# A change to a kernel

A Trainium2 kernel in raw Bass. Each change is traced through the code before it is run; then its result is given, and at the end why.

## The inputs

From the reference program:

~~~python
D_MODEL = 2048
BATCH = 1
SEQ = 256
DEPTH = 1
HEAD_DIM = 128
N_MIX_HEADS = D_MODEL // HEAD_DIM
NSA_HEADS = N_MIX_HEADS // 2
NSA_KV_GROUPS = 2
NSA_HPG = NSA_HEADS // NSA_KV_GROUPS
NSA_CMP_STRIDE = 16
NSA_CMP_LEN = 2 * NSA_CMP_STRIDE
NSA_SEL_BLOCK = 64
NSA_TOPN = 16
NSA_WINDOW = 512
NSA_FORCE_BONUS = 1.0e4
MOBA_HEADS = N_MIX_HEADS - NSA_HEADS
MOBA_BLOCK = 256
MOBA_TOPK = 3
Q_BLK = 64
MEM_LEN = 256
XA_HEADS = 4
XA_DIM = 128
PEER_HEADS = 8
PEER_NKEYS = 128
PEER_NEXPERTS = PEER_NKEYS * PEER_NKEYS
PEER_QDIM = 256
PEER_TOPK = 16
PEER_TOK_BLK = 128
DN_ALPHA = (2 * DEPTH) ** 0.25
DN_BETA = (8 * DEPTH) ** -0.25
LN_EPS = 1e-5
NSA_Q_COLS = NSA_HEADS * HEAD_DIM
NSA_KV_COLS = NSA_KV_GROUPS * HEAD_DIM
NSA_GATE_COLS = NSA_HEADS * 3
MOBA_COLS = MOBA_HEADS * HEAD_DIM
IN_SPLITS = [NSA_Q_COLS] + [NSA_KV_COLS] * 6 + [NSA_GATE_COLS] + [MOBA_COLS] * 3
IN_COLS = sum(IN_SPLITS)
kernel_name = 'nsa_moba_peer_deepnorm_hybrid'
def setup_inputs(seed: int = 0) -> dict:
    key = jax.random.key(seed)
    ks = jax.random.split(key, 24)
    nrm = lambda k, shape, s: jax.random.normal(k, shape, jnp.float32) * s
    L = DEPTH
    return {
        'x': nrm(ks[0], (BATCH, SEQ, D_MODEL), 1.0),
        'mem': nrm(ks[1], (BATCH, MEM_LEN, D_MODEL), 1.0),
        'w_in': nrm(ks[2], (L, D_MODEL, IN_COLS), D_MODEL ** -0.5),
        'cmp_pe_k': nrm(ks[3], (L, NSA_CMP_LEN, HEAD_DIM), 0.1),
        'cmp_w1_k': nrm(ks[4], (L, NSA_CMP_LEN, HEAD_DIM, HEAD_DIM), (NSA_CMP_LEN * HEAD_DIM) ** -0.5),
        'cmp_w2_k': nrm(ks[5], (L, HEAD_DIM, HEAD_DIM), HEAD_DIM ** -0.5),
        'cmp_pe_v': nrm(ks[6], (L, NSA_CMP_LEN, HEAD_DIM), 0.1),
        'cmp_w1_v': nrm(ks[7], (L, NSA_CMP_LEN, HEAD_DIM, HEAD_DIM), (NSA_CMP_LEN * HEAD_DIM) ** -0.5),
        'cmp_w2_v': nrm(ks[8], (L, HEAD_DIM, HEAD_DIM), HEAD_DIM ** -0.5),
        'w_out': nrm(ks[9], (L, NSA_Q_COLS + MOBA_COLS, D_MODEL), DN_BETA * (NSA_Q_COLS + MOBA_COLS) ** -0.5),
        'ln1_g': 1.0 + nrm(ks[10], (L, D_MODEL), 0.01),
        'ln1_b': nrm(ks[11], (L, D_MODEL), 0.01),
        'xa_wq': nrm(ks[12], (L, D_MODEL, XA_HEADS * XA_DIM), D_MODEL ** -0.5),
        'xa_wkv': nrm(ks[13], (L, D_MODEL, 2 * XA_HEADS * XA_DIM), D_MODEL ** -0.5),
        'xa_wo': nrm(ks[14], (L, XA_HEADS * XA_DIM, D_MODEL), DN_BETA * (XA_HEADS * XA_DIM) ** -0.5),
        'ln2_g': 1.0 + nrm(ks[15], (L, D_MODEL), 0.01),
        'ln2_b': nrm(ks[16], (L, D_MODEL), 0.01),
        'peer_wq': nrm(ks[17], (L, D_MODEL, PEER_HEADS * PEER_QDIM), D_MODEL ** -0.5),
        'peer_subkeys': nrm(ks[18], (L, PEER_HEADS, 2, PEER_NKEYS, PEER_QDIM // 2), (PEER_QDIM // 2) ** -0.5),
        'peer_u': nrm(ks[19], (L, PEER_NEXPERTS, D_MODEL), D_MODEL ** -0.5),
        'peer_v': nrm(ks[20], (L, PEER_NEXPERTS, D_MODEL), DN_BETA),
        'ln3_g': 1.0 + nrm(ks[21], (L, D_MODEL), 0.01),
        'ln3_b': nrm(ks[22], (L, D_MODEL), 0.01),
    }
def setup_inputs(seed=0):
    import zlib
    import numpy as np
    out = dict(_drawn_inputs(seed))
    spreads = {}
    factors = {'cmp_pe_k': 7.832, 'ln3_g': 5.529, 'ln3_b': 5.651}
    for name, (base, spread) in spreads.items():
        noise = np.random.default_rng([zlib.crc32(name.encode()), seed]).standard_normal(out[name].shape)
        drawn = base * np.exp(spread * noise) if base else spread * noise
        out[name] = __import__('jax').numpy.asarray(drawn.astype(out[name].dtype))
    for name, factor in factors.items():
        out[name] = (out[name] * factor).astype(out[name].dtype)
    return out
~~~

## The kernel

This version passes the check below. Parts that the changes do not touch are left out, as marked.

~~~python
from contextlib import ExitStack
import concourse.bass as bass
from concourse import mybir
F32 = mybir.dt.float32
F32R = mybir.dt.float32r
U32 = mybir.dt.uint32
ALU = mybir.AluOpType
ACT = mybir.ActivationFunctionType
AX_X = mybir.AxisListType.X
P = 128
T = 256
TT = T // P
D = 2048
KO = D // P
# ... lines 15 to 18 left out
N_CMP = T // CMP_STRIDE - 1
# ... lines 20 to 30 left out
S_V = 17
S_MQK = 29
S_WOUT = 45
S_XK = 61
S_XV = 65
S_XQ = 69
S_XO = 73
S_PQ = 77
S_U0 = 93
CHUNKS = 128
S_V0 = S_U0 + CHUNKS
N_SLOTS = S_V0 + CHUNKS
R = 4
# ... lines 44 to 58 stand in the diff
A_X = 4
A_MIX = A_X + 4
A_MEM = A_MIX + 4
A_H1 = A_MEM + 8
A_XO = A_H1 + XA_H
A_H2 = A_XO + 8
W1K_AT, W1V_AT = 5, 14
W_LO, W_PAIR, W_TWICE, W_COLS = 256, 384, 448, 512
UNITS = 24
DEEP = 3
HALF = CHUNKS // 2
RU = 6
RAW = 5
RH = 3
RW = 4
GROWS_AT = (16, 28)
GROWS_AFTER = (11, 22)
KEPT = 3
ENDING = CHUNKS - KEPT
QUAD = 4
# ... lines 79 to 102 stand in the diff
    return min(DENSE_Q, ((k - CHOICE_S + 1) * KO - 1) // STEPS + 1)
def chunks_ahead(n):
    return CHOICE_S + n * STEPS // KO
def v_places():
    places, uses, held = [], [0] * (RAW + len(GROWS_AT)), {}
    for u in range(CHUNKS):
        if u % RU < RAW:
            held[u % RU] = u - CHUNKS
            uses[u % RU] += 1
    for c in range(CHUNKS):
        grown = [RAW + i for i, at in enumerate(GROWS_AT) if c >= at]
        free = [b for b in grown if b not in held]
        b = free[0] if free else min(list(range(RAW)) + grown, key=held.get)
# ... lines 116 to 120 left out
class Steps:
    def __init__(self, eng, sem):
        self.eng, self.sem, self.n = eng, sem, 0
    def done(self, ins):
        ins.then_inc(self.sem, 1)
        self.n += 1
    def settle(self):
        self.eng.wait_ge(self.sem, self.n)
def build(nc, a):
    with ExitStack() as ctx:
        def sb(name, shape, dt=F32, c=ctx):
            return c.enter_context(nc.sbuf_tensor(name, shape, dt))
        def sem(name):
            return ctx.enter_context(nc.semaphore(name))
        bank = [ctx.enter_context(nc.psum_tensor(f"bank{i}", [P, 512], F32)) for i in range(8)]
        with ExitStack() as c0:
# ... lines 137 to 139 left out
            act_split = sb("act_split", [P, KO, 2, T], F32R, c0)
        with ExitStack() as c0:
            slots = sb("slots", [P, RU, 2048], c=c0)
            w_front = sb("w_front", [P, HALF, ND], c=c0)
            rows = sb("rows", [P, BUFS, D], c=c0)
            hrow = sb("hrow", [P, D], c=c0)
# ... lines 146 to 154 left out
        ident = sb("ident", [P, P])
# ... lines 156 to 159 left out
        with ExitStack() as c0:
            act_raw = sb("act_raw", [P, KO, T], c=c0)
        with ExitStack() as c0:
            CW = T + 16
            cmpT = sb("cmpT", [P, 4, CW], F32, c0)
            hidT = sb("hidT", [P, 2, 32], F32, c0)
            pe_raw = sb("pe_raw", [P, 2, CMP_LEN], F32, c0)
            w2 = sb("w2", [P, 2, P], F32, c0)
            quarters = sb("quarters", [P, 2, P], F32, c0)
            join = sb("join", [P, 32], F32, c0)
        with ExitStack() as c0:
            heads = sb("heads", [P, KO, T], c=c0)
        with ExitStack() as c0:
# ... lines 173 to 181 stand in the diff
        hres = sb("hres", [P, TT, D])
        with ExitStack() as c1:
            with ExitStack() as c2:
                sb("below_w1", [P, 12, T], c=c2)
                w1 = sb("w1", [P, 2, 2048], c=c2)
            qkT = sb("qkT", [P, 28, T], c=c1)
            vN = sb("vN", [P, TT, 1536], c=c1)
            dist = sb("dist", [P, 384], c=c1)
            distc = sb("distc", [P, TT, NSA_H, 16], c=c1)
            maskc = sb("maskc", [P, TT, NSA_H, 16], c=c1)
            pT = sb("pT", [P, 2, 384], c=c1)
            zc = sb("zc", [P, TT, NSA_H, 16], c=c1)
            pc = sb("pc", [P, TT, NSA_H, 16], c=c1)
# ... lines 195 to 210 left out
        with ExitStack() as c1:
            mem_raw = sb("mem_raw", [P, KO, T], c=c1)
            with ExitStack() as c2:
                pq_first = sb("pq_first", [P, 2, 2048], F32R, c2)
            with ExitStack() as c2:
# ... lines 216 to 225 left out
                eixf = sb("eixf", [P, PAIRS], c=c2)
                eix = sb("eix", [P, PAIRS], U32, c2)
# ... lines 228 to 236 left out
            xr = sb("xr", [P, XA_H, 2], c=c1)
            gb = sb("gb", [P, 2, D], c=c1)
        with ExitStack() as c2:
            sb("below_cross", [P, 15008], c=c2)
            bcross = sb("bcross", [P, 2, T], c=c2)
        with ExitStack() as c2:
            high_c = sb("high_c", [P, 2048], F32R, c2)
        h2T = sb("h2T", [P, KO, NU])
        iota_row = sb("iota_row", [P, P])
        eidx = sb("eidx", [P, GATHERS], U32)
        eidx_b = sb("eidx_b", [P, FIRST], U32)
        bpair = sb("bpair", [P, FIRST])
        gpair = sb("gpair", [P, GATHERS])
# ... lines 250 to 256 stand in the diff
        actT_hi, actT_lo = act_split[:, :, 0, :], act_split[:, :, 1, :]
        SQUARES = [P, PEER_H, TOPK, TOPK]
        def weights(k):
            return (w_front if k < HALF else w_back)[:, k % HALF, :]
        def raw_slot(c):
            b, _, n = PLACES[c]
            if b < RAW:
                return slots[:, b, :], x_part[b], n + 1
            return grown[:, b - RAW, :], grown_landed[b - RAW], n + 1
        def split(c):
            b = PLACES[c][0]
            lo = low_slots[:, b, :] if b < RAW else low_grown[:, b - RAW, :]
            return (high_a[:], high_b[:], high_c[:])[c % RH], lo
# ... lines 270 to 366 left out
        hrow_landed = sem("hrow_landed")
        eix_ready = sem("eix_ready")
        eidx_landed = sem("eidx_landed")
        gpair_landed = sem("gpair_landed")
        row_landed = [sem(f"row_landed{i}") for i in range(BUFS)]
        row_used = sem("row_used")
        wpair_gelu = sem("wpair_gelu")
        weights_psum = sem("weights_psum")
        bpair_gelu = sem("bpair_gelu")
        finished_ready = sem("finished_ready")
        weighted_ready = sem("weighted_ready")
# ... lines 378 to 380 left out
        hdram = nc.dram_tensor("h2_rows", (P, TT, D), F32, kind="Internal").ap()
        block = ctx.enter_context(nc.Block())
        @block.sync
        def _(sp):
# ... lines 385 to 406 left out
            for u in range(CHUNKS):
# ... lines 408 to 412 left out
            for c in range(CHUNKS):
# ... lines 414 to 416 left out
                elif before < 0:
                    sp.wait_ge(u_done, CHUNKS + before + 1)
# ... lines 419 to 422 left out
            for n, t in enumerate((1, 0)):
# ... lines 424 to 429 left out
        def _(pool):
            st = Steps(pool, pool_step)
            st.done(pool.memset(ident[:], 0.0))
# ... lines 433 to 438 left out
            st.done(pool.affine_select(out=ident[:], in_=ident[:], compare_op=ALU.not_equal, fill=1.0, base=0,
# ... lines 440 to 448 left out
            for h in range(NSA_H):
                pool.tensor_scalar(distc[:, :, h, :], distc[:, :, h, :], SLOPES[2 * h], None, ALU.mult).then_inc(consts, 1)
# ... lines 451 to 453 left out
            for u in range(UNITS):
                pool.wait_ge(r_ready, u + 1)
                for t, (c0, c1) in enumerate(((0, P), (P, 384))):
                    pool.tensor_scalar(z[:, u % DEEP, c0:c1], z[:, u % DEEP, c0:c1], rr[:, u % DEEP, t:t + 1], None,
                                       ALU.mult).then_inc(p_ready, 1)
            pool.wait_ge(act_lo, A_MIX)
            pool.dma_start(hres[:], a["x"]).then_inc(res_landed, 16)
            pool.dma_start(mem_raw[:], a["memT"]).then_inc(mem_landed, 16)
            for k in range(2):
                if k:
                    pool.wait_ge(ln_ready, 8)
                for j, name in enumerate((f"ln{k + 1}_g", f"ln{k + 1}_b")):
                    pool.dma_start(gb[:, j, :], a[name].partition_broadcast(P)).then_inc(gb_landed, 16)
            pool.wait_ge(ln_ready, 16)
            pool.wait_ge(slots_done, S_PQ + 1)
            pool.dma_start(subk[:], a["subkT"]).then_inc(subk_landed, 16)
            pool.iota(iota_row[:], [[1, P]], base=0, channel_multiplier=0, allow_small_or_imprecise_dtypes=True).then_inc(consts, 1)
# ... lines 471 to 487 stand in the diff
                if n == 2 * BUFS:
                    pool.wait_ge(pick_ready, TT)
                    for half in range(2):
# ... lines 491 to 499 stand in the diff
                    for half in range(2):
                        pool.dma_start(hrow[half * NS:(half + 1) * NS, :], hdram[NS:P, 1, :]).then_inc(hrow_landed, 16)
                if n == FIRST + 2 * GATHERS - 12:
                    pool.wait_ge(w_ready, HALF)
                    pool.dma_start(hend[:], hdram).then_inc(hend_landed, 16)
                    for j, name in enumerate(("ln3_g", "ln3_b")):
                        pool.dma_start(gb3[:, j, :], a[name].partition_broadcast(P)).then_inc(gb_landed, 16)
                table, k = (a["peer_u"], n - FIRST) if n < FIRST + GATHERS else (a["peer_v"], n - FIRST - GATHERS)
                pool.indirect_dma_start(rows[:, n % BUFS, :], None, table,
                                        bass.IndirectOffsetOnAxis(ap=eidx[:, k:k + 1], axis=0)).then_inc(row_landed[n % BUFS], 16)
        @block.tensor
        def _(pe):
            PASSES = ((0, 0), (0, 1), (1, 0))
            ring = (ring_hi, ring_lo)
            act = (actT_hi, actT_lo)
            def block_slot(s, n, lap=None, fresh=None, tiles=(0, KO)):
                if tiles[0] == 0 and s > 1:
                    pe.wait_ge(lo_ready, s + 1 if lap is None else lap + (s + 1))
                for k in range(*tiles):
# ... lines 519 to 528 left out
                    last = pe.matmul(bank[n % 2][:, 0:T], lo[:, k * P:(k + 1) * P], actT_hi[:, k, :], start=False,
                                     stop=(k == KO - 1), skip_group_check=True)
                if tiles[1] == KO:
                    last.then_inc(slots_done, 1)
            def row_slot(s, q, nq, outs, fresh=None):
# ... lines 534 to 537 left out
                for t in range(TT):
                    for j in range(4):
                        k = 4 * q + j
                        for n, (x, w) in enumerate(PASSES):
# ... lines 542 to 585 left out
            for t in range(TT):
                last = pe.transpose(bank[7][:, t * P:(t + 1) * P], gateT[:, t * P:(t + 1) * P], ident[:])
# ... lines 588 to 609 left out
            for t in range(TT):
                last = pe.transpose(bank[7][:, t * P:(t + 1) * P], pc[:, t].rearrange("p h n -> p (h n)"), ident[:])
# ... lines 612 to 618 left out
            def turn(u):
# ... lines 620 to 622 left out
                for i in range(3):
                    last = pe.transpose(bank[6 + u % 2][:, i * P:(i + 1) * P], z[:, u % DEEP, i * P:(i + 1) * P], ident[:])
# ... lines 625 to 676 left out
            def turn_residual(kq, banks, ready):
                pe.wait_ge(ln_ready, ready)
                for t in range(TT):
                    for i in range(4):
                        k = 4 * kq + i
                        last = pe.transpose(bank[banks[t]][:, i * P:(i + 1) * P], hres[:, t, k * P:(k + 1) * P], ident[:])
# ... lines 683 to 690 left out
            def turn_weights(h):
# ... lines 692 to 694 left out
                for kb in range(2):
                    for t in range(TT):
                        c = kb * T + t * P
                        last = pe.transpose(bank[6 + h % 2][:, c:c + P], xp[:, h, t * T + kb * P:t * T + kb * P + P], ident[:])
# ... lines 699 to 725 left out
            for t in range(TT):
                for j in range(NQ):
# ... lines 728 to 730 left out
                    for i in range(4):
                        for n, (x, w) in enumerate(PASSES):
# ... lines 733 to 736 left out
            def turn_half(t, q):
# ... lines 738 to 741 left out
                for i in range(4):
                    k = 4 * q + i
                    last = pe.transpose(bank[PQ_BANKS[t][q]][:, i * P:(i + 1) * P], hres[:, t, k * P:(k + 1) * P], ident[:])
                last.then_inc(ht_done, 1)
            def half_slot(t, q):
# ... lines 747 to 752 left out
                tokens = slice(t * P, (t + 1) * P)
                for k in range(4 * q, 4 * q + 4):
                    pe.matmul(out[:].rearrange("p (c t) -> p c t", c=2)[:, :, tokens], hi[:, k * P:(k + 1) * P],
                              act_split[:, k, :, tokens], start=(t == 0 and k == 0), stop=False, skip_group_check=True)
                    last = pe.matmul(out[:, tokens], lo[:, k * P:(k + 1) * P], actT_hi[:, k, tokens], start=False,
                                     stop=(k == KO - 1), skip_group_check=True)
# ... lines 759 to 781 left out
            def unit(k, tiles=(0, KO)):
                if tiles[0] == 0:
                    pe.wait_ge(tb_out, N_U + k - 1)
                    pe.wait_ge(x_part[k % RU], 16 * (k // RU + 1))
                for ko in range(*tiles):
                    last = pe.matmul(bank[(N_U + k) % 2][:, 0:NU], slots[:, k % RU, ko * P:(ko + 1) * P], h2T[:, ko, :],
                                     start=(ko == 0), stop=(ko == KO - 1))
                if tiles[1] == KO:
                    last.then_inc(u_done, 1)
            def quad(n):
                pe.wait_ge(oh1_ready, n + 1)
                pe.wait_ge(oh2_ready, n + 1)
                if n >= 4:
                    if n - 4 < DENSE_Q:
# ... lines 796 to 801 left out
                last.then_inc(g_mm, 1)
            for k in range(CHOICE_S - 1):
                unit(k)
            for t in range(TT):
                pe.wait_ge(pick_ready, t + 1)
                for c in range(3):
                    last = pe.transpose(bank[2 + t][:, c * P:(c + 1) * P], pick[:, t, c].rearrange("p h k -> p (h k)"), ident[:])
                last.then_inc(idx_psum, 1)
            unit(CHOICE_S - 1)
            for n in range(DENSE_Q):
                quad(n)
                for step in range(n * STEPS, (n + 1) * STEPS):
                    unit(CHOICE_S + step // KO, (step % KO, step % KO + 1))
# ... lines 815 to 822 stand in the diff
            def rest_products(c, j, first, final):
                hi, lo = split(c)
                cols = slice(j * 512, (j + 1) * 512)
                rest = bank[C_BANK + j]
                pe.matmul(rest[:, :], w_split[:, c % RW, W_PAIR:W_PAIR + P], hi[:, cols], start=first, stop=False,
                          skip_group_check=True)
                return pe.matmul(rest[0:NS, :], w_split[:, c % RW, P:ND], lo[:, cols], start=False, stop=final,
                                 skip_group_check=True)
            def whole_products(c, j, first, final):
                hi, lo = split(c)
                cols = slice(j * 512, (j + 1) * 512)
                whole = bank[V_BANKS[j]]
                pe.matmul(whole[:, :], w_split[:, c % RW, 0:P], hi[:, cols], start=first, stop=False, skip_group_check=True)
                pe.matmul(whole[:, :], w_split[:, c % RW, W_LO:W_LO + P], hi[:, cols], start=False, stop=False,
                          skip_group_check=True)
                return pe.matmul(whole[:, :], w_split[:, c % RW, 0:P], lo[:, cols], start=False, stop=final,
# ... lines 839 to 841 left out
            for c in range(ENDING):
                pe.wait_ge(w_ready, c + 1)
                pe.wait_ge(split_lo, c + 1)
                for j in range(NQ):
                    if c == 0 and j == 2:
                        pe.wait_ge(tb_out, N_U + CHUNKS)
# ... lines 848 to 850 left out
            def folded(j):
                pe.wait_ge(c_out, j + 1)
                cols = slice(j * 512, (j + 1) * 512)
                pe.matmul(bank[C_BANK + j][:, :], fold[:, NS:NS + P], hrow[:, cols], start=True, stop=False)
                pe.matmul(bank[C_BANK + j][:, :], fold[:, 0:P], accC[:, cols], start=False, stop=True).then_inc(back_ready, 1)
            for c in range(ENDING, CHUNKS):
                pe.wait_ge(w_ready, c + 1)
                pe.wait_ge(split_lo, c + 1)
            for j in range(NQ):
                for c in range(ENDING, CHUNKS):
                    last = rest_products(c, j, False, c == CHUNKS - 1)
                last.then_inc(rest_done, 1)
            pe.wait_ge(row_used, FIRST + 2 * GATHERS)
            for j in range(NQ):
                folded(j)
            for j in range(NQ):
                for c in range(ENDING, CHUNKS):
                    last = whole_products(c, j, False, c == CHUNKS - 1)
                last.then_inc(v_bank, 1)
        @block.scalar
        def _(act):
# ... lines 872 to 890 left out
            def block_cross(s, n, scale=None):
# ... lines 892 to 894 left out
                if scale is None:
                    ins = act.copy(bcross[:, n % 2, :], bank[n % 2][:, T:2 * T])
                else:
                    ins = act.mul(bcross[:, n % 2, :], bank[n % 2][:, T:2 * T], scale)
                ins.then_inc(block_half, 1)
# ... lines 900 to 951 left out
            def exponentials(u):
                act.wait_ge(nm_ready, u + 1)
                for t, (c0, c1) in enumerate(((0, P), (P, 384))):
# ... lines 955 to 1052 left out
            def turned_whole(t, q):
                n = (P, NU - P)[t]
# ... lines 1055 to 1073 left out
            def gelu(k):
# ... lines 1075 to 1077 left out
                if n:
                    if k - TEMPS >= CHOICE_S:
                        act.wait_ge(chunk_out, k - TEMPS - CHOICE_S + 1)
                    ins = act.activation(ga[:, k % TEMPS, 0:n], out[:, 0:n], ACT.Gelu_apprx_tanh)
                if n < NU:
                    ins = act.activation(weights(k)[:, n:NU], out[:, n:NU], ACT.Gelu_apprx_tanh)
                ins.then_inc(tb_out, 1)
            for k in range(CHOICE_S):
                gelu(k)
                if k == CHOICE_S - 4:
                    for t in (1, 0):
                        act.wait_ge(tv_ready, TT - t)
                        act.activation(pick[:, t, 2], tv[:, t], ACT.Exp).then_inc(te_done, 1)
                if k == CHOICE_S - 2:
                    act.wait_ge(spilled, 16)
                    for t in range(TT):
                        act.wait_ge(idx_psum, t + 1)
                        act.copy(idxT[:, :, t * P:(t + 1) * P],
                                 bank[2 + t][:, 0:384].rearrange("p (c t) -> p c t", c=3)).then_inc(idx_out, 1)
            def quad_copy(n):
                act.wait_ge(g_mm, n + 1)
                d = chunks_ahead(n) if n < DENSE_Q else 0
                t4 = slice(n * QUAD, (n + 1) * QUAD)
# ... lines 1101 to 1107 stand in the diff
                for k in range(chunks_ahead(n), chunks_ahead(n + 1)):
                    gelu(k)
            def split_high(m):
                tile, landing, count = raw_slot(m)
                act.wait_ge(landing, 16 * count)
                if m == 0:
                    act.wait_ge(g_mm, QUADS)
                elif m < RH:
                    act.wait_ge(u_done, (0, CHUNKS - 2, CHUNKS)[m])
                else:
                    act.wait_ge(split_used, m - RH + 1)
                act.copy(split(m)[0], tile).then_inc(split_hi, 1)
            def w_high(c):
                if c >= RW:
                    act.wait_ge(split_used, c - RW + 1)
                act.copy(w_split[:, c % RW, W_TWICE:W_TWICE + NS], weights(c)[:, P:ND])
                act.copy(w_split[:, c % RW, 0:ND], weights(c)).then_inc(w_hi, 1)
            for k in range(QUADS_S, CHUNKS):
                if k == BGELU_AT:
                    act.wait_ge(row_used, FIRST)
                    act.activation(bpair[:], bpair[:], ACT.Gelu_apprx_tanh).then_inc(bpair_gelu, 1)
                if FINISH_AT <= k < FINISH_AT + QUADS - DENSE_Q:
                    quad_copy(DENSE_Q + k - FINISH_AT)
                gelu(k)
                if k == CHUNKS - 5:
                    act.wait_ge(quad_out, DENSE_Q)
                    for c in range(RH):
                        w_high(c)
                if k == CHUNKS - 2:
# ... lines 1137 to 1139 left out
            act.wait_ge(chunk_out, CHUNKS - CHOICE_S)
            for m in range(CHUNKS - RH):
                w_high(m + RH)
                split_high(m + RH)
                if m == WGELU_AT:
                    act.wait_ge(row_used, WGELU_ROW)
# ... lines 1146 to 1152 left out
        def _(dve):
# ... lines 1154 to 1162 left out
            def block_sum(n, dst, scale=1.0):
                dve.wait_ge(block_half, n + 1)
                dve.scalar_tensor_tensor(out=dst, in0=bank[n % 2][:, 0:T], scalar=scale, in1=bcross[:, n % 2, :], op0=ALU.mult,
                                         op1=ALU.add).then_inc(tb_out, 1)
# ... lines 1167 to 1184 left out
            dve.tensor_reduce(join[:], ident[:].rearrange("p (j n) -> p n j", j=4), AX_X, ALU.add).then_inc(join_ready, 1)
# ... lines 1186 to 1188 left out
            def blocks_sum(kv):
                dve.wait_ge(const_landed, 32)
                for g in range(GROUPS):
                    src = cmpT[:, 2 * kv + g, 0:CW]
                    windows = bass.AP(src.tensor, src.offset, [src.ap[0], [1, CMP_LEN], [CMP_STRIDE, 16]])
                    ins = dve.tensor_tensor(blocks[:, :, 16 * g:16 * g + 16], windows,
                                            pe_raw[:, kv, :].unsqueeze(2).broadcast_to([P, CMP_LEN, 16]), ALU.add)
                    st.done(ins)
# ... lines 1197 to 1210 left out
            for s in range(S_GATE, S_V + 5):
                low(s + AHEAD)
                if s == S_GATE:
# ... lines 1214 to 1217 left out
                    for h in range(NSA_H):
                        g = h // (NSA_H // GROUPS)
                        ins = dve.tensor_copy(hid_m[:, h, 16 * h:16 * h + N_CMP], hidT[:, 1, 16 * g:16 * g + N_CMP])
                    ins.then_inc(hidm_ready, 1)
            dve.wait_ge(gate_exp, 1)
            gflat = gates[:].rearrange("p t h b -> p (t h b)")
            st.done(dve.tensor_scalar(gflat, gflat, 1.0, None, ALU.add))
# ... lines 1225 to 1228 left out
            st.done(dve.tensor_tensor(zc[:].rearrange("p t h n -> p (t h n)"), bank[6][:, 0:256],
                                      distc[:].rearrange("p t h n -> p (t h n)"), ALU.add))
# ... lines 1231 to 1233 left out
            wide = lambda ap: th(ap).unsqueeze(2).broadcast_to([P, TT * NSA_H, 16])
            st.done(dve.tensor_reduce(th(mc), thn(zc), AX_X, ALU.max))
# ... lines 1236 to 1239 left out
            st.done(dve.tensor_tensor(thn(pc), thn(pc), thn(maskc), ALU.mult))
            st.settle()
            st.done(dve.tensor_reduce(th(dc), thn(pc), AX_X, ALU.add))
# ... lines 1243 to 1247 left out
            st.done(dve.tensor_tensor(th(mc), th(dc), gates[:, :, :, 0].rearrange("p t h -> p (t h)"), ALU.mult))
            st.settle()
            st.done(dve.tensor_tensor(thn(pc), thn(pc), wide(mc), ALU.mult))
# ... lines 1251 to 1255 left out
            def biased(u):
# ... lines 1257 to 1261 left out
                dve.scalar_tensor_tensor(out=z[:, u % DEEP, :], in0=dist[:], scalar=slope, in1=bank[4 + u % 2][:, 0:384],
                                         op0=ALU.mult, op1=ALU.add).then_inc(z_done, 1)
                dve.wait_ge(z_done, u + 1)
                for t, (c0, c1) in enumerate(((0, P), (P, 384))):
                    ins = dve.tensor_reduce(nm[:, u % DEEP, t:t + 1], z[:, u % DEEP, c0:c1], AX_X, ALU.max, negate=True)
                ins.then_inc(nm_ready, 1)
            def normed(u):
# ... lines 1269 to 1272 left out
                ins = dve.reciprocal(rr[:, u % DEEP, :], rs[:, u % DEEP, :])
                if h < NSA_H:
                    st.done(ins)
                    st.settle()
                    ins = dve.tensor_tensor(rr[:, u % DEEP, :], rr[:, u % DEEP, :], gates[:, :, h, 1 + u % 3], ALU.mult)
                ins.then_inc(r_ready, 1)
# ... lines 1279 to 1295 left out
            def add_rows(s, bank0, j, scale, nb, stat):
                for t in range(TT):
                    h = hres[:, t, j * 512:(j + 1) * 512]
                    dve.scalar_tensor_tensor(out=h, in0=h, scalar=scale, in1=bank[bank0 + t][:, :], op0=ALU.mult,
                                             op1=ALU.add).then_inc(dve_nb, 1)
# ... lines 1301 to 1304 left out
            def norm(gains, n, meanwhile=()):
# ... lines 1306 to 1310 left out
                st.done(dve.tensor_scalar(rstd[:], mv2[:, :, 1], EPS, None, ALU.add))
# ... lines 1312 to 1317 left out
                for j in range(NQ + 1):
# ... lines 1319 to 1321 left out
                    if j < NQ:
                        c = slice(j * 512, (j + 1) * 512)
                        for t in range(TT):
                            st.done(dve.scalar_tensor_tensor(out=hres[:, t, c], in0=hres[:, t, c], scalar=mv2[:, t, 0:1],
                                                             in1=gains[:, 0, c], op0=ALU.subtract, op1=ALU.mult))
                    if j:
                        c = slice((j - 1) * 512, j * 512)
                        dve.wait_ge(dve_step, marked)
                        for t in range(TT):
                            dve.scalar_tensor_tensor(out=hres[:, t, c], in0=hres[:, t, c], scalar=rstd[:, t:t + 1],
                                                     in1=gains[:, 1, c], op0=ALU.mult, op1=ALU.add).then_inc(ln_ready, 1)
                    if spare and j in (0, 2):
                        spare.pop(0)()
            def add_folded(j):
                h = hend[:, 1, j * 512:(j + 1) * 512]
                dve.wait_ge(back_ready, j + 1)
                dve.scalar_tensor_tensor(out=h, in0=h, scalar=ALPHA, in1=bank[C_BANK + j][:, :], op0=ALU.mult,
                                         op1=ALU.add).then_inc(dve_nb, 1)
# ... lines 1340 to 1347 left out
            for n, k in enumerate(HEAD_QUARTERS):
# ... lines 1349 to 1375 left out
            def cross_max(h):
                dve.wait_ge(xs_ready, h + 1)
                st.done(dve.tensor_reduce(xm[:, h, :], bank[2 + h][:].rearrange("p (t k) -> p t k", t=TT), AX_X, ALU.max))
                st.settle()
                dve.tensor_scalar(xm[:, h, :], xm[:, h, :], -SCALE, None, ALU.mult).then_inc(xm_ready, 1)
# ... lines 1381 to 1385 left out
            def cross_norm(h):
# ... lines 1387 to 1389 left out
                for t in range(TT):
                    dve.tensor_scalar(xp[:, h, t * T:(t + 1) * T], xp[:, h, t * T:(t + 1) * T], xr[:, h, t:t + 1], None,
                                      ALU.mult).then_inc(xp_ready, 1)
# ... lines 1393 to 1401 left out
            def add_half(t, j):
                dve.wait_ge(slots_done if t else xo_first, S_XO + j + 1 if t else j + 1)
                h = hres[:, t, j * 512:(j + 1) * 512]
                dve.scalar_tensor_tensor(out=h, in0=h, scalar=ALPHA, in1=bank[XO_BANKS[t][j]][:, :], op0=ALU.mult,
                                         op1=ALU.add).then_inc(dve_nb, 1)
                dve.wait_ge(dve_nb, 8 + 4 * t + j + 1)
                st.done(dve.bn_stats(stats[:, t, j, :], h))
            def half_variance(t):
# ... lines 1410 to 1412 left out
                st.done(dve.tensor_scalar(rstd[:, t:t + 1], mv2[:, t, 1:2], EPS, None, ALU.add))
                st.settle()
                dve.reciprocal(rstd[:, t:t + 1], rstd[:, t:t + 1]).then_inc(var_ready, 1)
            def centred(t, j, gains, res=hres):
                h = res[:, t, j * 512:(j + 1) * 512]
                st.done(dve.scalar_tensor_tensor(out=h, in0=h, scalar=mv2[:, t, 0:1], in1=gains[:, 0, j * 512:(j + 1) * 512],
                                                 op0=ALU.subtract, op1=ALU.mult))
                return st.n
            def scaled(t, j, gains, mark, turn, res=hres):
# ... lines 1422 to 1424 left out
                dve.scalar_tensor_tensor(out=h, in0=h, scalar=rstd[:, t:t + 1], in1=gains[:, 1, j * 512:(j + 1) * 512],
                                         op0=ALU.mult, op1=ALU.add).then_inc(ln_ready, 1)
# ... lines 1427 to 1467 left out
                    st.done(dve.max(top(b, 0), values(b)))
                st.settle()
                for b in range(n):
                    st.done(dve.max_index(index(b, 0), top(b, 0), values(b)))
                for b in range(n):
                    st.done(dve.match_replace(values(b), top(b, 0), values(b), TAKEN))
                st.settle()
                for b in range(n):
                    st.done(dve.max(top(b, 1), values(b)))
                st.settle()
                for b in range(n):
                    st.done(dve.max_index(index(b, 1), top(b, 1), values(b)))
                st.settle()
# ... lines 1481 to 1489 stand in the diff
                    dve.tensor_tensor(wpair[:], wpair[:], gpair[:], ALU.mult).then_inc(wpair_ready, 1)
                    dve.wait_ge(wpair_ready, 1)
                    dve.wait_ge(row_used, FIRST + GATHERS)
                dve.wait_ge(row_landed[b], 16 * (n // BUFS + 1))
                if n < FIRST + GATHERS:
                    to = bpair[:, n:n + 1] if n < FIRST else apair[:, k:k + 1]
                    ins = dve.scalar_tensor_tensor(out=rows[:, b, :], in0=rows[:, b, :], scalar=1.0, in1=hrow[:], op0=ALU.mult,
                                                   op1=ALU.mult, accum_out=to)
                elif n == FIRST + GATHERS:
                    ins = dve.tensor_scalar(hrow[:], rows[:, b, :], wpair[:, k:k + 1], None, ALU.mult)
                else:
                    dve.wait_ge(row_used, n)
                    ins = dve.scalar_tensor_tensor(out=hrow[:], in0=rows[:, b, :], scalar=wpair[:, k:k + 1], in1=hrow[:],
                                                   op0=ALU.mult, op1=ALU.add)
                ins.then_inc(row_used, 1)
            seen = 0
            def gathers(upto):
                nonlocal seen
                while seen < min(upto, FIRST + 2 * GATHERS):
                    gathered(seen)
                    seen += 1
            for t in (1, 0):
# ... lines 1512 to 1521 left out
                st.done(dve.tensor_tensor(cand[:, :, 0:top, :].rearrange("p h r c -> p h (r c)"), backs,
                                          fronts[:, :, 0:1].broadcast_to([P, PEER_H, TOPK]), ALU.add))
                st.done(dve.tensor_tensor(cand[:, :, top:RUNS - 1, :], fronts[:, :, 1:RUN].unsqueeze(3).broadcast_to(most),
                                          backs[:, :, 0:RUN].unsqueeze(2).broadcast_to(most), ALU.add))
                st.done(dve.tensor_tensor(cand[:, :, RUNS - 1, :], fronts[:, :, RUN:TOPK],
                                          backs[:, :, 0:1].broadcast_to([P, PEER_H, RUN]), ALU.add))
# ... lines 1528 to 1540 left out
                st.done(dve.scalar_tensor_tensor(out=rank[:, 0], in0=run, scalar=float(RUNS - 1), in1=col, op0=ALU.is_ge,
                                                 op1=ALU.mult))
                st.done(dve.tensor_scalar(rank[:, 1], run, 1.0, float(RUN), ALU.is_equal, ALU.mult))
# ... lines 1544 to 1547 left out
                st.done(dve.tensor_tensor(rank[:, 0], rank[:, 0], run, ALU.add))
                st.done(dve.tensor_tensor(rank[:, 1], rank[:, 1], col, ALU.add))
                spread = lambda ap: ap.unsqueeze(2).broadcast_to([P, PEER_H, TOPK])
# ... lines 1551 to 1553 left out
                count = iota_row[:, 0:TOPK].unsqueeze(1).unsqueeze(1).broadcast_to(SQUARES)
                dve.wait_ge(consts, NSA_H + 1)
                for c in range(2):
                    st.done(dve.tensor_tensor(hot, tjf[:, c].unsqueeze(3).broadcast_to(SQUARES), count, ALU.is_equal))
                    st.settle()
                    st.done(dve.tensor_tensor(hot, hot, indices[:, :, c, :].unsqueeze(2).broadcast_to(SQUARES), ALU.mult))
                    st.settle()
                    st.done(dve.tensor_reduce(pick[:, t, c].rearrange("p h k -> p (h k)"),
                                              hot.rearrange("p h i j -> p (h i) j"), AX_X, ALU.add))
# ... lines 1563 to 1565 left out
                if t == 1:
                    flat = lambda c: pick[:, 1, c].rearrange("p h k -> p (h k)")
                    st.done(dve.scalar_tensor_tensor(out=eixf[:], in0=flat(0), scalar=float(NKEYS), in1=flat(1), op0=ALU.mult,
                                                     op1=ALU.add))
                    st.settle()
                    dve.tensor_copy(eix[:], eixf[:]).then_inc(eix_ready, 1)
            dve.wait_ge(te_done, TT)
            for t in range(TT):
                st.done(dve.tensor_reduce(gsum[:, t], pick[:, t, 2], AX_X, ALU.add))
            st.settle()
            st.done(dve.reciprocal(gsum[:], gsum[:]))
            st.settle()
            for t in range(TT):
                dve.tensor_tensor(pick[:, t, 2], pick[:, t, 2], spread(gsum[:, t]), ALU.mult).then_inc(pick_ready, 1)
            st.done(dve.memset(fold[:, NS:P], 0.0))
# ... lines 1581 to 1588 stand in the diff
                if n >= HOTS:
                    dve.wait_ge(g_mm, n - HOTS + 1)
                for j in range(QUAD):
                    tok = n * QUAD + j
                    ins = dve.tensor_scalar(oh1[:, n % HOTS, j, :], iota_row[:], idxT[:, 0, tok:tok + 1], idxT[:, 2, tok:tok + 1],
                                            ALU.is_equal, ALU.mult)
                ins.then_inc(oh1_ready, 1)
                dve.tensor_tensor(oh2[:, n % HOTS], iota_row[:].unsqueeze(1).broadcast_to([P, QUAD, P]),
                                  idxT[:, 1, n * QUAD:(n + 1) * QUAD].unsqueeze(2).broadcast_to([P, QUAD, P]),
                                  ALU.is_equal).then_inc(oh2_ready, 1)
            def quad_gates(n):
                dve.wait_ge(quad_copied, n + 1)
                dve.wait_ge(tb_out, N_U + chunks_ahead(n))
                w = w_front[:, 0:chunks_ahead(n), n * QUAD:(n + 1) * QUAD]
                dve.tensor_tensor(w, bank[4 + n % 4][:].rearrange("p (t k) -> p k t", t=QUAD)[:, 0:chunks_ahead(n), :], w,
                                  ALU.mult).then_inc(quad_out, 1)
            def chunk_gates(k):
                n = QUAD * quads_ahead(k)
                dve.wait_ge(tb_out, N_U + k + 1)
                dve.tensor_tensor(weights(k)[:, 0:n], ga[:, k % TEMPS, 0:n], weights(k)[:, 0:n], ALU.mult).then_inc(chunk_out, 1)
            for n in range(DENSE_Q):
# ... lines 1610 to 1616 left out
            quad_gates(DENSE_Q - 1)
# ... lines 1618 to 1620 left out
                dve.tensor_tensor(lo, raw_slot(m)[0], hi.bitcast(F32), ALU.subtract).then_inc(split_lo, 1)
            def w_low(c):
                dve.wait_ge(w_hi, c + 1)
                w = w_split[:, c % RW, :]
                dve.tensor_tensor(w[:, W_LO:W_LO + ND], weights(c), w[:, 0:ND].bitcast(F32), ALU.subtract).then_inc(w_ready, 1)
            def finishing(n):
                if n == 0:
                    dve.wait_ge(weights_psum, 1)
                    dve.tensor_tensor(idxT[:, 2, NU:ND], idxT[:, 2, NU:ND], bank[2][:, 0:NB], ALU.mult).then_inc(finished_ready, 1)
                    dve.wait_ge(finished_ready, 1)
                one_hots(DENSE_Q + n)
            late = chunks_ahead(DENSE_Q - 2)
            for k in range(QUADS_S, CHUNKS):
# ... lines 1634 to 1641 stand in the diff
                    chunk_gates(late)
                    late += 1
                gathers(in_units(k))
                if k == CHUNKS - 3:
                    dve.wait_ge(quad_copied, QUADS)
                    for c in range(RH):
                        w_low(c)
            split_low(0)
            chunk_gates(CHUNKS - 1)
            for m in range(1, RH):
                split_low(m)
            for m in range(CHUNKS - RH):
                w_low(m + RH)
# ... lines 1655 to 1663 left out
            def add_whole(j):
                dve.wait_ge(v_bank, j + 1)
                h = hend[:, 0, j * 512:(j + 1) * 512]
                dve.scalar_tensor_tensor(out=h, in0=h, scalar=ALPHA, in1=bank[V_BANKS[j]][:, :], op0=ALU.mult,
                                         op1=ALU.add).then_inc(whole_out, 1)
# ... lines 1669 to 1695 left out
def lay_out(x):
    import numpy as np
    f = {k: np.asarray(v) for k, v in x.items()}
    def columns(w):
        n = w.shape[1] // P
        return w.reshape(KO, P, n, P).transpose(2, 1, 0, 3).reshape(n, P, KO * P)
    def rows(w):
        q, n = w.shape[0] // 512, w.shape[1] // 512
# ... lines 1704 to 1710 left out
    stream[S_GATE].reshape(P, KO, P)[:, :, 0:24] = c["gl"].reshape(KO, P, 24).transpose(1, 0, 2)
# ... lines 1712 to 1722 left out
    stream[S_U0:S_V0] = f["peer_u"][0].reshape(CHUNKS, P, KO, P).transpose(0, 3, 2, 1).reshape(CHUNKS, P, 2048)
    stream[S_V0:] = f["peer_v"][0].reshape(CHUNKS, P, D)
    pe = np.ascontiguousarray(np.stack([f["cmp_pe_k"][0].T, f["cmp_pe_v"][0].T], axis=1))
    turned = lambda z: np.ascontiguousarray(z[0].T.reshape(KO, P, T).transpose(1, 0, 2))
# ... lines 1727 to 1739 left out
def kernel(**inputs):
# ... lines 1741 to 1744 left out
    aps = {n: nc.dram_tensor(f"in_{n}", v.shape, F32, kind="ExternalInput").ap() for n, v in arrays.items()}
# ... lines 1746 to 1749 left out
~~~

## The check

Each version is built for the chip and then run in the instruction-level simulator with its race detector on. The run must end, and the outputs must be finite and agree with the reference within bounds. A version can fail by a data race, a semaphore race, a deadlock, NaN or inf, wrong values, a read of memory that it has not written, or a refusal by the build. The simulator fills memory that was never written with NaN and refuses most reads of bytes that still belong to an earlier tile.

## Change 1, to the kernel above

~~~diff
--- before.py
+++ after.py
@@ -44,15 +44,17 @@
 AHEAD = R - 1
 ND = 192
 NS = T - ND
-NU = 160
+NU = 144
 NB = ND - NU
 PAIRS = PEER_H * TOPK
 RUN = 8
 RUNS = TOPK // RUN + RUN
 CANDS = RUNS * RUN
 GATHERS = PAIRS * NS // P
-SHARES = P // NB
-FIRST = PAIRS // SHARES
+CLASSES = (32, 16)
+SETS = [PAIRS * tokens // P for tokens in CLASSES]
+FIRST = sum(SETS)
+PIECES = [P // tokens for tokens in CLASSES]
 BUFS = 3
 N_NQ, N_GATE, N_MQK, N_XK, N_XQ, N_PQ, N_U = 8, 16, 17, 33, 37, 41, 57
 B_KS, B_KW, B_NQ, B_MQ = 0, 2, 4, 12
@@ -79,24 +81,28 @@
 HOTS = 3
 DENSE_Q = NU // QUAD
 QUADS = ND // QUAD
-CHOICE_S = 22
+CHOICE_S = 27
 STEPS = 12
 QUADS_S = CHOICE_S + DENSE_Q * STEPS // KO
 TEMPS = 3
-BGELU_AT, TURN_AT, FINISH_AT = 58, 62, 66
-WGELU_AT = 28
-IN_CHOICE, IN_U, IN_V = 4, 44, GATHERS * 2
+BGELU_AT, TURN_AT, FINISH_AT = 88, 91, 94
+WGELU_AT = 42
+IN_CHOICE, IN_QUADS, IN_U = 4, 28, 76
 WGELU_ROW = FIRST + GATHERS
 def in_quads(n):
-    return IN_CHOICE + (FIRST - IN_CHOICE) * (n + 1) // DENSE_Q
+    return IN_CHOICE + (IN_QUADS - IN_CHOICE) * (n + 1) // DENSE_Q
 def in_units(k):
-    return FIRST + IN_U * (k + 1 - QUADS_S) // (CHUNKS - QUADS_S)
+    return IN_QUADS + (IN_U - IN_QUADS) * (k + 1 - QUADS_S) // (CHUNKS - QUADS_S)
 def in_chunks(m):
     rest = FIRST + 2 * GATHERS - in_units(CHUNKS - 1)
     done = in_units(CHUNKS - 1) + min(rest, rest * (m + 1) // (ENDING - 4))
-    if done > WGELU_ROW and m < WGELU_AT + 4:
+    if done > WGELU_ROW and m < WGELU_AT + 2:
         return WGELU_ROW
     return done
+def first_token(c):
+    return NU - P + sum(CLASSES[:c])
+def first_set(c):
+    return sum(SETS[:c])
 def quads_ahead(k):
     if k < CHOICE_S:
         return 0
@@ -173,9 +179,7 @@
             oh1 = sb("oh1", [P, HOTS, QUAD, P], c=c0)
             oh2 = sb("oh2", [P, HOTS, QUAD, P], c=c0)
             idxT = sb("idxT", [P, 3, T], c=c0)
-            spread_w = sb("spread_w", [P, SHARES, FIRST], c=c0)
-            share = sb("share", [P, SHARES], c=c0)
-            take = sb("take", [P, NB], c=c0)
+            spread_w = sb("spread_w", [P, len(CLASSES), P], c=c0)
         with ExitStack() as c0:
             w_split = sb("w_split", [P, RW, W_COLS], F32R, c0)
             high_a = sb("high_a", [P, 2048], F32R, c0)
@@ -250,7 +254,10 @@
         apair = sb("apair", [P, GATHERS])
         wpair = sb("wpair", [P, GATHERS])
         fold = sb("fold", [P, NS + P])
+        share = sb("share", [P, sum(PIECES)])
+        take = sb("take", [P, NB])
         ga = sb("ga", [P, TEMPS, NU])
+        sb("fill_back", [P, (3 * 160 + 16 * 160 + 2 * 32 - (3 * NU + 16 * NU + 2 * FIRST + sum(PIECES) + NB))])
         with ExitStack() as c2:
             accC = sb("accC", [P, D], c=c2)
         w_back = sb("w_back", [P, HALF, ND])
@@ -471,17 +478,24 @@
             pool.dma_start(hdram, hres[:]).then_inc(spilled, 16)
             pool.wait_ge(slots_done, S_U0)
             pool.wait_ge(spilled, 16)
-            for e in range(SHARES):
-                pool.dma_start(hrow[e * NB:(e + 1) * NB, :], hdram[NU - P:NS, 1, :]).then_inc(hrow_landed, 16)
+            def class_rows(c):
+                n, at = CLASSES[c], first_token(c)
+                for e in range(PIECES[c]):
+                    pool.dma_start(hrow[e * n:(e + 1) * n, :], hdram[at:at + n, 1, :]).then_inc(hrow_landed, 16)
+            def class_indices(c):
+                n, at, s = CLASSES[c], first_token(c), first_set(c)
+                for e in range(PIECES[c]):
+                    pool.dma_start(eidx_b[e * n:(e + 1) * n, s:s + SETS[c]],
+                                   eix[at:at + n, e * SETS[c]:(e + 1) * SETS[c]]).then_inc(eidx_landed, 16)
+            class_rows(0)
             pool.wait_ge(eix_ready, 1)
-            for e in range(SHARES):
-                pool.dma_start(eidx_b[e * NB:(e + 1) * NB, :],
-                               eix[NU - P:NS, e * FIRST:(e + 1) * FIRST]).then_inc(eidx_landed, 16)
-            pool.wait_ge(eidx_landed, 16 * SHARES)
+            class_indices(0)
+            pool.wait_ge(eidx_landed, 16 * PIECES[0])
             for n in range(FIRST):
                 if n >= BUFS:
                     pool.wait_ge(row_used, n - BUFS + 1)
                 if n == BUFS:
+                    class_indices(1)
                     for half in range(2):
                         pool.dma_start(eidx[half * NS:(half + 1) * NS, :],
                                        eix[NS:P, half * GATHERS:(half + 1) * GATHERS]).then_inc(eidx_landed, 16)
@@ -491,9 +505,13 @@
                         pool.dma_start(gpair[half * NS:(half + 1) * NS, :],
                                        pick[NS:P, 1, 2].rearrange("p h k -> p (h k)")[:, half * GATHERS:(half + 1) * GATHERS]
                                        ).then_inc(gpair_landed, 16)
+                if n == SETS[0]:
+                    pool.wait_ge(eidx_landed, 16 * sum(PIECES) + 32)
+                if n == SETS[0] + BUFS - 1:
+                    class_rows(1)
                 pool.indirect_dma_start(rows[:, n % BUFS, :], None, a["peer_u"],
                                         bass.IndirectOffsetOnAxis(ap=eidx_b[:, n:n + 1], axis=0)).then_inc(row_landed[n % BUFS], 16)
-            pool.wait_ge(eidx_landed, 16 * SHARES + 32)
+            pool.wait_ge(eidx_landed, 16 * sum(PIECES) + 32)
             for n in range(FIRST, FIRST + 2 * GATHERS):
                 pool.wait_ge(row_used, n - BUFS + 1)
                 if n == FIRST + BUFS - 1:
@@ -815,8 +833,10 @@
             for k in range(QUADS_S, CHUNKS):
                 if k == TURN_AT:
                     pe.wait_ge(weighted_ready, 1)
-                    pe.matmul(bank[2][:, 0:NB], spread_w[:].rearrange("p e f -> p (e f)"), take[:], start=True,
-                              stop=True).then_inc(weights_psum, 1)
+                    for c, n in enumerate(CLASSES):
+                        at = sum(CLASSES[:c])
+                        last = pe.matmul(bank[2][:, at:at + n], spread_w[:, c, :], take[:, at:at + n], start=True, stop=True)
+                    last.then_inc(weights_psum, 1)
                 if FINISH_AT <= k < FINISH_AT + QUADS - DENSE_Q:
                     quad(DENSE_Q + k - FINISH_AT)
                 unit(k)
@@ -1101,7 +1121,7 @@
                 gate = bank[4 + n % 4][:].rearrange("p (t k) -> p k t", t=QUAD)
                 act.copy(w_front[:, d:HALF, t4], gate[:, d:HALF, :])
                 act.copy(w_back[:, :, t4], gate[:, HALF:CHUNKS, :]).then_inc(quad_copied, 1)
-            act.wait_ge(eidx_landed, 16 * SHARES + 32)
+            act.wait_ge(eidx_landed, 16 * sum(PIECES) + 32)
             act.wait_ge(gpair_landed, 32)
             for n in range(DENSE_Q):
                 quad_copy(n)
@@ -1481,9 +1501,11 @@
             def gathered(n):
                 b, k = n % BUFS, (n - FIRST) % GATHERS
                 if n == 0:
-                    dve.wait_ge(hrow_landed, 16 * SHARES)
+                    dve.wait_ge(hrow_landed, 16 * PIECES[0])
+                if n == SETS[0]:
+                    dve.wait_ge(hrow_landed, 16 * sum(PIECES))
                 if n == FIRST:
-                    dve.wait_ge(hrow_landed, 16 * SHARES + 32)
+                    dve.wait_ge(hrow_landed, 16 * sum(PIECES) + 32)
                 if n == FIRST + GATHERS:
                     dve.wait_ge(wpair_gelu, 1)
                     dve.wait_ge(gpair_landed, 32)
@@ -1581,8 +1603,10 @@
             for c in (0, P):
                 st.done(dve.tensor_tensor(fold[:, c:c + NS], ident[:, 0:NS], ident[:, NS:P], ALU.add))
             dve.wait_ge(spilled, 16)
-            st.done(dve.tensor_reduce(share[:], ident[:].rearrange("p (e b) -> p e b", e=SHARES), AX_X, ALU.add))
-            st.done(dve.tensor_reduce(take[:], ident[:].rearrange("p (e b) -> p b e", e=SHARES), AX_X, ALU.add))
+            for c, n in enumerate(CLASSES):
+                e, at = sum(PIECES[:c]), sum(CLASSES[:c])
+                st.done(dve.tensor_reduce(share[:, e:e + PIECES[c]], ident[:].rearrange("p (e b) -> p e b", b=n), AX_X, ALU.add))
+                st.done(dve.tensor_reduce(take[:, at:at + n], ident[:].rearrange("p (e b) -> p b e", b=n), AX_X, ALU.add))
             gathers(IN_CHOICE)
             dve.wait_ge(idx_out, 2)
             def one_hots(n):
@@ -1634,8 +1658,12 @@
                 if k == BGELU_AT + 1:
                     st.settle()
                     dve.wait_ge(bpair_gelu, 1)
-                    dve.tensor_tensor(spread_w[:], share[:].unsqueeze(2).broadcast_to([P, SHARES, FIRST]),
-                                      bpair[:].unsqueeze(1).broadcast_to([P, SHARES, FIRST]), ALU.mult).then_inc(weighted_ready, 1)
+                    for c in range(len(CLASSES)):
+                        e, s, shape = sum(PIECES[:c]), first_set(c), [P, PIECES[c], SETS[c]]
+                        ins = dve.tensor_tensor(spread_w[:, c, :].rearrange("p (e f) -> p e f", e=PIECES[c]),
+                                                share[:, e:e + PIECES[c]].unsqueeze(2).broadcast_to(shape),
+                                                bpair[:, s:s + SETS[c]].unsqueeze(1).broadcast_to(shape), ALU.mult)
+                    ins.then_inc(weighted_ready, 1)
                 if FINISH_AT - 1 <= k < FINISH_AT - 1 + QUADS - DENSE_Q:
                     finishing(k - (FINISH_AT - 1))
                 while late < k:
~~~

### Trace

1. The diff, hunk by hunk.
 - Constants: NU 160→144 (NB 48), CLASSES (32,16), SETS [32,16], FIRST 48, PIECES [4,8].
 - Schedule: CHOICE_S 27, the three unit marks, WGELU_AT 42, IN_QUADS 28, IN_U 76, `in_chunks` cap, new `first_token`, `first_set`.
 - SBUF: `spread_w` becomes [P,2,P]; `share` and `take` move after `fold`; `fill_back` is added.
 - Pool: `class_rows`, `class_indices`, moved waits on `eidx_landed`, a second load of `hrow`.
 - PE: two matmuls into bank 2. ACT: a new count for `eidx_landed`.
 - DVE: waits on `hrow_landed`, reductions per class, `spread_w` products per class.

2. Space and aliasing. The group oh1 1536 + oh2 1536 + idxT 768 + spread_w 256 = 4096 floats, exactly the size of `hres` (2×2048), which starts at the same base. It stays below `h2T`. `high_c` covers 2048 floats of `h2T`, which is now 16·144 = 2304, so it still lies inside. The tail before `accC` is 2304+128+64+48+48+64+64+64+192+12+48+432+212 = 3680 floats. The old tail was 2560+128+64+32+32+64+64+64+192+480 = 3680. `w_back` therefore keeps its place, apart from any alignment rounding of a 48-byte tensor, which is a few bytes. `share` and `take` lie where `mem_raw` lay, which is dead after the cross stage.

3. Does the second load of `hrow` overtake readers? `class_rows(1)` is issued at n = 34, after `pool.wait_ge(row_used, n - BUFS + 1)` = 32, so gathers 0..31 have finished with class 0. DVE at n = 32 waits for 16·12 = 192; the loads give 64 + 128. The third load comes at n = 50 after row_used 48, and DVE waits for 224. No increment of a later load can satisfy an earlier wait, since each later load is issued only after a row_used that follows the earlier wait. Closed.

4. Indices. Pool waits for 64 on `eidx_landed`, then at n = 3 issues 8 + 2 DMAs, for a total of 64+128+32 = 224. The wait at n = 32 is 16·12+32 = 224, and ACT waits for the same count before its copies. Class 1 writes columns 32:48 of `eidx_b` while gathers read columns below 32, so the bytes are disjoint. The wait `pick_ready` at n = 6 needs row_used 4, which `gathers(IN_CHOICE)` supplies. Closed.

5. Mapping. Class 0 is rows 16..47 of tile 1 and class 1 is rows 48..63, global tokens 144..175 and 176..191. With p = (e,b), `share` selects e and `take` selects b, so bank 2 gets [(e f), at+b] = bpair[e·n+b, s+f]. The pair number e·SETS+f runs 4·32 = 128 and 8·16 = 128. The product with `idxT[:, 2, NU:ND]` matches. The second start=True clears bits over the bank but not data, as the Trainium skill's PSUM page states, and the first product is already complete. Closed.

6. Quads. DENSE_Q = 36, QUADS_S = 27+432//16 = 54. At k = 27 `quads_ahead` is 15//12+1 = 2, matching chunks_ahead 27, 27, 28. At k = 53 it is 431//12+1 = 36. PE's 432 steps end exactly at unit 53. `late` starts at chunks_ahead(34) = 52. The loop body between is partly left out.

7. Unit marks. in_units(84) = 28+48·31//74 = 48, so row_used reaches FIRST in DVE iteration 84. ACT waits for it at k = 88. Its own gelu(87) needs chunk 84, gated in DVE iteration 85, so no cycle. DVE at 89 waits for bpair_gelu, issued before gelu(88). PE at 91 waits for weighted_ready, and DVE at 93 waits for weights_psum. Quads 36..47 run at 94..105, each one-hot one unit earlier. Closed.

8. Does `spread_w` survive until read? It lies in the `high_a` bytes; split_high(0) waits g_mm 48, behind the turn at 91 in PE order. Closed.

9. The last mark is WGELU_AT = 42. ACT runs `w_high(m + RH)`, `split_high(m + RH)`, then `if m == WGELU_AT: act.wait_ge(row_used, WGELU_ROW)`, with WGELU_ROW = 48+64 = 112. At that point ACT has issued w_high up to 45, so w_hi is at most 46. Can DVE reach row 112 without another w_hi?
 - in_units(127) = 76, rest = 176−76 = 100, divisor ENDING−4 = 121.
 - m = 41: 4200//121 = 34, giving 110.
 - m = 42: 4300//121 = 35, giving 111.
 - m = 43: 4400//121 = 36, giving 112.
 - m = 44: 4500//121 = 37, giving 113; the cap `m < WGELU_AT + 2` no longer applies.

10. DVE's loop begins each trip with `w_low(m + RH)`, whose first line is `dve.wait_ge(w_hi, c + 1)`. Trip 43 is w_low(46) and waits for w_hi 47. That increment comes from ACT's w_high(46) in its trip 43, behind the wait for row_used 112 in trip 42. With `gathers(in_chunks(m))` run in trip m, DVE leaves trip 42 with row_used = 111. ACT waits for 112 and DVE waits for ACT. The cycle closes one row short.

11. The same count on the version before: in_units(127) = 76, rest 84, row 96. m = 27: 84·28//121 = 19, giving 95. m = 28: 84·29//121 = 20, giving 96. ACT's wait stood at m = 28, after w_high(31), which DVE's trip 28 needs. The old mark was the earliest admissible one under this reading. By the same rule the new one would be 43, and it stands at 42.

12. The call of `in_chunks` is in left-out lines of the DVE loop. The function compares its own argument with WGELU_AT, which ACT compares with its m, so the two share a scale. A call with a later argument would free the wait, but no printed line shows one.

13. Forecast. Layout, loads, mapping and the earlier marks close. The one fault found is the cycle between ACT at m = 42 (row_used 112) and DVE at m = 43 (w_hi 47). It depends on counts, not on timing, and would be met on every schedule. A hang is expected, with the unseen call as the remaining doubt.

Verdict before the run: it deadlocks (chance of passing: 23 in 100).

### Result

The version deadlocked.

~~~text
DeadlockException: Deadlock detected!
simulate(): machine quiescent with 13 timeline(s) still parked — deadlock:
  Core 0: ACT waits for DVE, DVE waits for ACT.
  Core 0: ACT is stuck at I-12188 (Activation, kernel.py:1166): row_used (Sem216) is 111 and must be >= 112. DVE I-14901 (TensorScalarPtr, kernel.py:1518) would add 1, but comes 2 instructions after I-14897, where DVE is stuck; 64 more instructions would add to it.
  Core 0: DVE is stuck at I-14897 (TensorTensor, kernel.py:1649): w_hi (Sem192) is 46 and must be >= 47. ACT I-12191 (TensorCopy, kernel.py:1144) would add 1, but comes 2 instructions after I-12188, where ACT is stuck; 81 more instructions would add to it.
  Core 0: PE is stuck at 
~~~

## Trying a fix

Steps 9 to 11 found this fault: ACT holds at row_used 111 of 112, DVE at w_hi 46 of 47. `WGELU_AT = 42` set it off. The mark must stand at 43, behind `w_high(46)`; moving it alone keeps the gather schedule but for trip 44. The message is cut at PE.

~~~diff
--- before.py
+++ after.py
@@ -87,5 +87,5 @@
 TEMPS = 3
 BGELU_AT, TURN_AT, FINISH_AT = 88, 91, 94
-WGELU_AT = 42
+WGELU_AT = 43
 IN_CHOICE, IN_QUADS, IN_U = 4, 28, 76
 WGELU_ROW = FIRST + GATHERS
~~~

With the mark at 43, ACT issues `w_high(46)` before it waits; w_hi reaches 47, so DVE's trip 43 can run and brings row_used to 76 + 36 = 112. The cap now covers trip 44, which would otherwise give 113, and trip 45 gives 114, after ACT's wait. Space is unchanged. The remaining risk lies in what the hang hid: final values, the later `hend` load and left-out lines. That risk is modest. Chance of passing: 86 in 100.

The patched version passed the check.

The run confirms that moving the mark alone lets the version end with matching outputs; the patched version was not run on a chip. The patch cures the fault: the wait now follows `w_high(46)`. "The mark must stand at 43" is too strong: 43 is the earliest trip that works with `in_chunks` as it stands. `ENDING - 6` as divisor in `in_chunks` would also reach the row in trip 42; not run.

## Why change 1 failed

The rule comes from the code: each engine's stream is in order and the waits are counts, so a wait for a gather row may stand only behind every increment that the Vector engine needs to finish that row. In the kernel before, 76 + 84·29//121 = 96 was reached in trip 28, exactly at its mark, with no slack. A chip would hang as well (not run), since both waits are real semaphore waits that no timing can satisfy.

The trace in hindsight. The forecast was right. Steps 9 and 10 decided it. Step 11 is sound too: the old mark had no slack, and the patched version, with the mark that this step names, passes. Step 12 left open where `in_chunks` is called, because the call is in left-out lines; the stuck value of `row_used` fits trip 42 having done only the rows of `in_chunks(42)`. Step 2's statement that `share` and `take` lie where `mem_raw` lay, which is dead by then, rests partly on left-out allocations. Steps 6 and 7 also rest partly on left-out loop lines.

To carry over. When a change alters how many gathers there are, the pace at which one engine works through them, or a mark itself, recompute for each mark at which another engine waits for a row count the first trip that reaches the count, and check that this trip needs no increment issued behind that wait.
